# A change to a kernel

A Trainium2 kernel in raw Bass. Each change is traced through the code before it is run; then its result is given, and at the end why.

## The inputs

From the reference program:

~~~python
D_MODEL = 1024
BATCH = 1
SEQ = 512
DEPTH = 1
GRID_W = 64
N_HEADS = 8
HEAD_DIM = 64
ATTN_WIDTH = N_HEADS * HEAD_DIM
CONV_WIDTH = D_MODEL // 2
CONV_K = 3
WIN_ROWS_MAX = 8
WIN_COLS = 16
Q_COL_BLOCK = 16
KEY_COL_SPAN = 32
D_FF = 4 * D_MODEL
EPS = 1e-6
NEG_INF = -1e30
PROJ_SPLITS = [ATTN_WIDTH, ATTN_WIDTH, ATTN_WIDTH, CONV_WIDTH, CONV_WIDTH, CONV_WIDTH, D_MODEL]
PROJ_WIDTH = 3 * ATTN_WIDTH + 3 * CONV_WIDTH + 2 * D_MODEL
DEPTH_2 = 2
N_A_LAYERS = DEPTH_2 // 2
N_B_LAYERS = DEPTH_2 - N_A_LAYERS
D_FF_2 = 2816
RMS_EPS = 1e-6
RWKV_HEAD = 64
RWKV_HEADS = D_MODEL // RWKV_HEAD
DECAY_LORA = 64
AAA_LORA = 64
GATE_LORA = 128
GN_EPS = 64e-5
ATT_HEAD = 64
Q_HEADS = D_MODEL // ATT_HEAD
KV_HEADS = 4
GROUP = Q_HEADS // KV_HEADS
WINDOW = 128
BLOCK = 128
KV_WIDTH = KV_HEADS * ATT_HEAD
MASK_VALUE = -1e30
_drawn_inputs = setup_inputs
def setup_inputs(seed=0):
    out = dict(first_inputs(seed))
    for name, value in second_inputs(seed + 1).items():
        if name != "x":
            out[name + "_2"] = value
    return out
def setup_inputs(seed=0):
    import zlib
    import numpy as np
    out = dict(_drawn_inputs(seed))
    spreads = {}
    factors = {'q_norm_g': 8.0,
     'k_norm_g': 8.0,
     'rwkv_w1_2': 8.0,
     'rwkv_w2_2': 8.0,
     'rwkv_gn_b_2': 3.492,
     'attn_b_q_2': 8.0}
    for name, (base, spread) in spreads.items():
        noise = np.random.default_rng([zlib.crc32(name.encode()), seed]).standard_normal(out[name].shape)
        drawn = base * np.exp(spread * noise) if base else spread * noise
        out[name] = __import__('jax').numpy.asarray(drawn.astype(out[name].dtype))
    for name, factor in factors.items():
        out[name] = (out[name] * factor).astype(out[name].dtype)
    return out
~~~

## The kernel

This version passes the check below. Parts that the changes do not touch are left out, as marked.

~~~python
from contextlib import ExitStack
import numpy as np
from concourse import mybir
from concourse.alu_op_type import AluOpType as ALU
F32 = mybir.dt.float32
F32R = mybir.dt.float32r
ACT = mybir.ActivationFunctionType
AX_X = mybir.AxisListType.X
P = 128
T = 512
D = 1024
NT = D // P
# ... lines 13 to 16 left out
CH = 64
NCH = T // CH
# ... lines 19 to 37 left out
VEC = {}
# ... lines 39 to 53 left out
NCST = _c0
# ... lines 55 to 81 left out
def na_tables():
    r, cc = np.divmod(np.arange(P), 16)
    kr, kc = np.divmod(np.arange(256), 32)
    mask = np.zeros((P, 3, 256), np.float32)
    rel_r = kr[None, :] - r[:, None] + 7
    rel_c = np.zeros((P, 3, 256), np.int64)
    for n, j in enumerate((0, 1, 3)):
        q = 16 * j + cc
        key = NA_KEY0[j] + kc
# ... lines 91 to 101 left out
def build(nc, x_in, stream, vec_in, cst_in, spread_in, restart_in, bias_in, mask_in, swa_in,
          x_out):
    ctx = ExitStack()
    with ctx:
# ... lines 106 to 114 left out
        work = sb("work", [P, 24, T])
# ... lines 116 to 125 left out
        area = sb("area", [P, 32, T])
# ... lines 127 to 131 left out
        ps = ctx.enter_context(nc.psum_tensor("ps", [P, 8, 512], F32))
        spill = nc.dram_tensor("spill", [8, P, NT, T], F32).ap()
        R_, K_, V_, LW_, A_, G_, Y_, BON_ = range(8)
        S = {n: sem(n) for n in (
            "vecs_loaded", "consts_loaded", "x_loaded", "x2_loaded", "bias_loaded", "spread_loaded", "swa_loaded", "out_stored",
            "raw0_loaded", "raw1_loaded", "hi_made", "lo_made", "slab_mm", "banks0_free", "banks1_free",
            "half_mm", "half_out", "half_sq", "hi_half", "sq_made", "sq_added", "sum_mm", "mean_made", "root_made", "diag_made", "rstd_mm", "gdiag_made", "grstd_mm",
# ... lines 139 to 145 stand in the diff
            "job_mm", "dve_jobs", "act_jobs", "pe_waited",
            "g_loaded", "g7_loaded", "gn_sq", "gn_root", "gn_affine", "gn_recip", "gn_gated", "gn_hi", "gn_lo",
# ... lines 148 to 150 left out
        def c(name, a=0, n=None, p0=0, p1=P):
            n = n if n is not None else {"ident": 128, "ones": 128, "blk64": 128, "blk1": 128, "sel": 16}.get(name, 64)
            return cst[p0:p1, CST[name] + a:CST[name] + a + n]
# ... lines 154 to 162 left out
        spread, rows16, restart = yflat[:, 0:1024], yflat[0:16, 1024:1536], yflat[:, 1536:2048]
# ... lines 164 to 167 left out
        sinks = cst[:, NCST - 16:NCST]
        p_buf = yflat[:, 0:2056].rearrange("p (b h k) -> p b h k", b=4, h=2)
        pt_buf = yflat[:, 2056:3080].rearrange("p (b h a k) -> p b h a k", b=2, h=2, a=2)
        swa_mask = work[:, 18:20, :].rearrange("p k t -> p (k t)")[:, 0:514].rearrange("p (b k) -> p b k", b=2)
        NEG_MAX, SUM, MAX, RECIP = 12, 16, 20, 24
        KEYS = (256, 257)
        def tiny(at, t, count=2):
            return small[:, at + 2 * (t % count):at + 2 * (t % count) + 2]
# ... lines 176 to 196 left out
        made = 0
# ... lines 198 to 207 left out
        made = 0
# ... lines 209 to 216 left out
        SCORE_BANKS = (6, 0)
        TURN_BANKS = (4, 2)
        STEPS = (16, 32)
# ... lines 220 to 223 left out
        kkc, rk_sums = yflat[:, 3080:3592], yflat[:, 3592:3720]
        gn_var, gn_root, gn_rstd = yflat[:, 3720:3728], yflat[:, 3728:3736], yflat[:, 3736:3744]
# ... lines 226 to 234 stand in the diff
            if name in BY_TILE:
                return area[:, BY_TILE[name] + 8 * (m % 2), :]
            if name == "v":
# ... lines 238 to 267 stand in the diff
                    ORDER.append((kind, m + late))
                if m == NT - 1 and late == 0 and kind in SPLIT_AFTER:
                    ORDER.append(("split", SPLIT_AFTER[kind]))
        TURNS = {}
        for n in range(len(ORDER) - 1):
            kinds = (ORDER[n][0], ORDER[n + 1][0])
            if kinds in BESIDE:
                TURNS[ORDER[n], ORDER[n + 1]] = BESIDE[kinds]
        ORDER += LAST
# ... lines 277 to 318 stand in the diff
            k = work[64 * h:64 * h + 64, 4 + t // 4, :].rearrange("p (r c) -> p r c", c=64)
            return [k[:, :, NA_KEY0[t % 4]:NA_KEY0[t % 4] + 32]]
# ... lines 321 to 370 left out
        def _(pool):
# ... lines 372 to 375 left out
            def split(first, end):
# ... lines 377 to 389 left out
            def rwkv_pool():
                pool.wait_ge(S["v_spilled"], 64)
                for m in range(1, NT):
                    K, R, b = rw("K", m), rw("R", m), rw("b", m)
# ... lines 394 to 425 left out
            def softmax(a):
                g0, steps = 16 * a, STEPS[a]
# ... lines 428 to 433 left out
                        nc.gpsimd.tensor_copy(vb_buf[:, t % 2, :].rearrange("p (r c) -> p r c", c=32), v).then_inc(S["at_vblk"], 1)
# ... lines 435 to 465 left out
        def _(pe):
            mm = nc.tensor.matmul
# ... lines 468 to 561 left out
            def ffn(f):
                for cn, kt in enumerate(FFN_CHUNKS):
                    key, first = f"ffn{f}_{cn}", FIRST[f"ffn{f}_in{cn}"]
# ... lines 565 to 576 left out
            def attention(a, q_of, k_of, v_of):
                g0, steps = 16 * a, STEPS[a]
                for t in range(steps + 4):
                    if a == 1 and t == 3:
                        pe.wait_ge(banks_free[1], FIRST["o2"] // 2)
# ... lines 582 to 591 stand in the diff
                        inst.then_inc(S["at_s"], 1)
                        if t < 4:
                            stay_warm(1, bank=5 if a else 4)
                    if 3 <= t <= steps + 2:
                        u = t - 3
                        if a == 0:
                            if u:
                                pe.wait_ge(S["at_vtok"], u)
                            pe.wait_ge(S["at_vblk"], u + 1)
# ... lines 601 to 603 left out
                            inst.then_inc(S["at_vt"], 1)
                        pe.wait_ge(S["at_p"], g0 + u + 1)
# ... lines 606 to 611 left out
                        inst.then_inc(S["at_pt"], 1)
                    if t >= 4:
                        u = t - 4
                        pe.wait_ge(S["at_ptsb"], g0 + u + 1)
                        if a == 0:
                            pe.wait_ge(S["at_vtok"], u + 1)
                        if u:
                            pe.wait_ge(S["at_osb"], g0 + u)
                        for h in range(2):
                            for part in range(2):
                                v = vt_buf[:, u % 2, part, 64 * h:64 * h + 64] if a == 0 else v_of(u, h, part)
                                inst = mm(ps[64 * h:64 * h + 64, 3, 0:128], v, pt_buf[:, u % 2, h, part, :],
                                          start=(part == 0), stop=(part == 1))
# ... lines 625 to 633 stand in the diff
                    inst = mm(out[64 - a:128 - a] if crossed else out[a:b], lhs[a:b], rhs[a:b], start=start, stop=stop)
                return inst
# ... lines 636 to 639 left out
            def rwkv_steps(kind, m):
                chunk = lambda tile, n: tile[:, 64 * n:64 * n + 64]
# ... lines 642 to 655 left out
                if kind == "gx":
                    for t in range(4):
                        for h in range(2):
                            inst = mm(out[64 * h:64 * h + 64, 128 * t:128 * t + 128],
                                      gn_rstd[:, 2 * t + h:2 * t + h + 1].broadcast_to([P, 64]), c("ident"), start=True, stop=True)
                    yield inst
                    return
# ... lines 663 to 668 stand in the diff
                        inst = by_head(half, chunk(rw("KabT", m), n), before_turns(chunk(rw("X", m), n), int(kind[2])))
                    elif kind[:2] == "LX":
                        y = before_turns(chunk(rw("LY" + kind[2], m), n), int(kind[2]))
# ... lines 672 to 678 left out
                    else:
                        names = PRODUCTS[kind]
                        for i in range(0, len(names), 2):
# ... lines 682 to 687 stand in the diff
                    inst = product(s, m, k, hid_hi, work_r, end, begin)
                return inst
            def output_step(kind, k):
                pe.wait_ge(S["gn_lo"], SPLITS.index(k) + 1)
# ... lines 692 to 699 stand in the diff
                seen = {}
                def made(name, count):
                    if seen.get(name, 0) < count:
                        pe.wait_ge(S[name], count)
                        seen[name] = count
                def ready(kind, m):
                    if kind == "gs":
                        pe.wait_ge(S["gn_sq"], m + 1)
                    if kind == "gx":
                        pe.wait_ge(S["gn_recip"], m + 1)
# ... lines 710 to 716 stand in the diff
                    if kind == "bonus":
# ... lines 718 to 732 stand in the diff
                    if alone:
                        ready(*second)
                    while left + others:
                        for n in range(min(ones, left)):
                            inst = next(one)
                            left -= 1
                            if not left:
                                inst.then_inc(S["job_mm"], 1)
                        for n in range(min(twos, others)):
                            inst = next(two)
                            others -= 1
                            if not others:
                                inst.then_inc(S["job_mm"], 1)
# ... lines 746 to 843 left out
                    slabs(FIRST[name], 4, hi, lo, begin=1)
# ... lines 845 to 858 stand in the diff
            out_products(0, 7, end=True).then_inc(S["slab_mm"], 1)
# ... lines 860 to 871 left out
            inst.then_inc(S["vtok_mm"], 1)
# ... lines 873 to 879 left out
        def _(act):
            af = nc.scalar.activation
# ... lines 882 to 968 left out
            def ffn(f, free=None, x_ready=None):
                if f != 2:
                    pre(f"ffn{f}_pre", free, x_ready)
                for cn, n in enumerate(FFN_CHUNKS):
                    first = FIRST[f"ffn{f}_in{cn}"]
                    key = f"ffn{f}_{cn}"
# ... lines 975 to 993 left out
                        post_slabs(f"ffn{f}_post", first + n, head=last_pair)
# ... lines 995 to 1008 stand in the diff
                        if u >= 2:
                            act.wait_ge(S["at_o"], u - 1)
                        nc.scalar.copy(vt_buf[:, u % 2, :, :], ps[:, 5, 0:256].rearrange("p (a k) -> p a k", a=2)).then_inc(S["at_vtok"], 1)
                    if 3 <= t <= steps + 2:
                        u = t - 3
                        act.wait_ge(S["at_pt"], g0 + u + 1)
                        if u >= 2:
# ... lines 1016 to 1021 stand in the diff
                    if k < NT:
# ... lines 1023 to 1025 left out
                        af(scratch[:, k % 2, :], u_now(k), ACT.Copy, scale=omu[:, NT * MIX[j] + k:NT * MIX[j] + k + 1]).then_inc(S["t_made"], 1)
                    if k == 0:
                        wait()
                    if k:
                        e = NT * j + k - 1
                        act.wait_ge(S["mix_made"], e + 1)
                        nc.scalar.copy(dst[:, k - 1, :], scratch[:, 2 + (k - 1) % 2, :]).then_inc(S["mix_hi"], 1)
# ... lines 1033 to 1101 left out
            def keys(m):
# ... lines 1103 to 1105 left out
                af(kkc, IN_K, ACT.Copy, scale=vec("k_k", m)).then_inc(S["kkc_made"], 1)
                act.wait_ge(S["a_loaded"], 16 * (m + 1))
                af(rw("K", m), in_a(m), ACT.Identity, scale=vec("k_a", m), bias=oma[:, m:m + 1]).then_inc(S["at_made"], 1)
            def decays(m):
                act.wait_ge(S["cum_made"], m + 1)
                af(grown[:, :, 1:65], cum.rearrange("p (n t) -> p n t", t=CH), ACT.Exp, scale=-DECAY).then_inc(S["grown_made"], 1)
                act.wait_ge(S["grown_made"], m + 1)
                af(cum, cum, ACT.Exp, scale=DECAY).then_inc(S["inv_made"], 1)
            def rwkv_act_jobs():
                for kind, m in ORDER:
                    if kind == "LY0":
                        act.wait_ge(S["job_mm"], JOB[kind, m])
# ... lines 1118 to 1124 stand in the diff
                    if kind == "sq":
                        act.wait_ge(S["dve_jobs"], OUT["y", m][1])
                        if m:
                            act.wait_ge(S["job_mm"], JOB["gs", m - 1])
                        af(gn_square, work[:, m, :], ACT.Square).then_inc(S["gn_sq"], 1)
                    if kind == "gq":
                        act.wait_ge(S["dve_jobs"], OUT["gs", m][1])
                        if m:
                            act.wait_ge(S["gn_recip"], m)
                        af(gn_root, gn_var, ACT.Sqrt).then_inc(S["gn_root"], 1)
                    if kind == ("gq" if m < NT - 1 else "scale"):
                        act.wait_ge(S["dve_jobs"], OUT["bonus", m][1])
                        af(work[:, 8 + m, :], work[:, 8 + m, :], ACT.Identity, bias=vec("gn_b", m)).then_inc(S["gn_affine"], 1)
                    if kind == "split":
# ... lines 1139 to 1155 stand in the diff
            nc.scalar.copy(w_hi[:, 0, :], w_raw[:, 0, :]).then_inc(S["hi_made"], 1)
            for k in range(NT):
                if k % 4 == 0:
                    act.wait_ge(S["x2_loaded"] if k else S["x_loaded"], 16)
                af(act_hi[:, k, :], x[:, k, :], ACT.Copy, scale=vec(GAIN["first"], k)).then_inc(S["uhi_made"], 1)
# ... lines 1161 to 1165 left out
            act.dma_start(spread[0:16, :], spread_in).then_inc(S["spread_loaded"], 16)
            def square_qk(i, s):
                for n in (s, 2 + s):
                    act.wait_ge(banks_free[s], 4 + n // 2)
                    af(pairs(area)[:, 8 + n // 2 * 4 + s], pairs(work)[:, n], ACT.Square).then_inc(S["qk_sq"], 1)
# ... lines 1171 to 1235 left out
        def _(dve):
# ... lines 1237 to 1239 left out
            copy = nc.vector.tensor_copy
            def add_squares(name, n):
                sq = pairs(squares(name))
# ... lines 1243 to 1286 left out
            def post_slabs(name, first, body):
# ... lines 1288 to 1297 left out
                sq = squares(name)
# ... lines 1299 to 1301 left out
            def post(name, factor):
                norm(name, factor, added=True)
                for k in range(NT + 3):
# ... lines 1305 to 1309 left out
                    elif k < NT and k % 2 and name in PRE_AFTER:
                        beside = ps[:, 2 + k // 2 % 2, :]
# ... lines 1312 to 1332 left out
            def ffn(f):
                if f != 2:
                    pre(f"ffn{f}_pre")
                for cn, n in enumerate(FFN_CHUNKS):
                    first, key = FIRST[f"ffn{f}_in{cn}"], f"ffn{f}_{cn}"
                    with dve.Fori(0, n // 2) as i:
# ... lines 1339 to 1341 left out
                        dve.wait_ge(S["gate_made"], i + (GATE_STEPS[key] + 1))
                        scaled(work[:, 8:10, :], 0).then_inc(banks_free[0], 1)
                        dve.drain()
                        dve.wait_ge(S["slab_mm"], i * 2 + (first + 2))
                        tt(banks(2), banks(2), work[:, 8:10, :], ALU.mult).then_inc(S["prod_made"], 1)
                        dve.wait_ge(S["hid_hi_made"], i + (PAIR_STEPS[key] + 1))
                        tt(pairs(hid_lo)[:, i], banks(2), pairs(hid_hi)[:, i].bitcast(F32), ALU.subtract).then_inc(banks_free[1], 1)
                    first += n
                    if cn == 0:
                        slabs(first, 4, lambda i, s: copy(pairs(ybuf)[:, i * 2 + s], banks(2 * s)).then_inc(banks_free[s], 1))
                    elif cn == 1:
                        slabs(first, 4, add_to(ybuf))
                    else:
                        post_slabs(f"ffn{f}_post", first, lambda at, p: tt(ybuf[:, at, 0:T], p, ybuf[:, at, 0:T], ALU.add))
# ... lines 1356 to 1361 stand in the diff
                        if t >= 4:
                            dve.wait_ge(S["at_pt"], g0 + t - 3)
                        for h in range(2):
# ... lines 1365 to 1370 stand in the diff
                            dve.wait_ge(S["at_exp"], g0 + t - 1)
                        ts(tiny(NEG_MAX, t), tiny(MAX, t), -1.0, None, ALU.mult).then_inc(S["at_max"], 1)
                    if 1 <= t <= steps:
                        u = t - 1
                        dve.wait_ge(S["at_exp"], g0 + u + 1)
                        if u >= 4:
                            dve.wait_ge(S["at_p"], g0 + u - 3)
                        nc.vector.reciprocal(tiny(RECIP, u, 4), tiny(SUM, u)).then_inc(S["at_recip"], 1)
                    if t >= 4:
                        u = t - 4
                        tile, j = divmod(u, 4)
                        dve.wait_ge(S["at_o"], g0 + u + 1)
                        copy(work[:, tile, 128 * j:128 * j + 128], ps[:, 3, 0:128]).then_inc(S["at_osb"], 1)
            def rwkv_dve():
# ... lines 1385 to 1433 left out
                post_slabs("mixer0_post", FIRST["rwkv_o"], lambda at, p: copy(ybuf[:, at, 0:T], p))
                post("mixer0_post", 1.0)
            def chunks(tile):
# ... lines 1437 to 1442 stand in the diff
                    dve.wait_ge(S["prep_done"], m)
                nc.vector.tensor_tensor_scan(cum, restart, IN_LW, 0.0, ALU.mult, ALU.add).then_inc(S["cum_made"], 1)
            def products_0():
                K, R, b = rw("K", 0), rw("R", 0), rw("b", 0)
# ... lines 1447 to 1449 left out
                dve.drain()
                tt(rw("rk", 0), IN_R, K, ALU.mult)
                dve.wait_ge(S["grown_made"], 1)
                tt(chunks(R), chunks(IN_R), grown[:, :, 1:65], ALU.mult).then_inc(S["rk_made"], 1)
# ... lines 1454 to 1456 left out
                dve.wait_ge(S["job_mm"], JOB["spread", 0])
                tt(kkc, kkc, ps[:, BANK["spread", 0], :], ALU.mult).then_inc(S["dve_jobs"], 1)
                dve.drain()
                tt(b, kkc, in_a(0), ALU.mult)
                tt(chunks(rw("KK", 0)), chunks(kkc), grown[:, :, 0:64], ALU.mult)
                dve.drain()
                tt(b, b, cum, ALU.mult).then_inc(S["prep_done"], 1)
# ... lines 1464 to 1470 stand in the diff
                            w = work[:, m, :]
                            dve.wait_ge(S["gn_sq"], NT)
# ... lines 1473 to 1480 left out
                    if kind == "gr":
                        dve.wait_ge(S["gn_root"], m + 1)
                        if m:
                            dve.wait_ge(S["job_mm"], JOB["gx", m - 1])
                        nc.vector.reciprocal(gn_rstd, gn_root).then_inc(S["gn_recip"], 1)
                        continue
                    if kind == "split":
                        dve.wait_ge(S["gn_hi"], SPLITS.index(m) + 1)
                        tt(work_r[:, m, :], work[:, m, :], hid_hi[:, m, :].bitcast(F32), ALU.subtract).then_inc(S["gn_lo"], 1)
                        continue
                    dve.wait_ge(S["job_mm"], JOB[kind, m])
                    if kind == "gs":
                        if m:
                            dve.wait_ge(S["gn_root"], m)
                        ts(gn_var, ps[:, 7, 128:136], GN_EPS, None, ALU.add).then_inc(S["dve_jobs"], 1)
                        continue
                    if kind[0] == "S" and kind != "spread":
                        n = int(kind[1])
# ... lines 1499 to 1504 stand in the diff
                    if kind == "gx":
                        w = work[:, m, :]
                        if m == NT - 1:
                            dve.drain()
                            inst = tt(w, w, p, ALU.mult)
                            dve.drain()
                            tt(w, w, work[:, 8 + m, :], ALU.add).then_inc(S["gn_gated"], 1)
                        else:
# ... lines 1513 to 1523 stand in the diff
                        inst = tt(chunks(rw("X", m)), chunks(rw("X", m)), mask("eye"), ALU.add)
                    elif kind[:2] == "LY":
# ... lines 1526 to 1529 left out
                    elif kind[:2] == "LX":
                        x_even = before_turns(rw("X", m), level)
                        inst = tt(x_even, half, x_even, ALU.add)
# ... lines 1533 to 1551 stand in the diff
            nc.vector.memset(spare[:], 1.0).then_inc(S["spare_set"], 1)
            dve.wait_ge(S["vecs_loaded"], 16)
# ... lines 1554 to 1675 left out
            for s in range(2):
                dve.wait_ge(S["slab_mm"], FIRST["kv"] + s + 1)
                at = VEC["b_kv"] + 2 * s
# ... lines 1679 to 1702 left out
    def put(name, w, width=256, tiles=None):
# ... lines 1704 to 1748 left out
def kernel(**inputs):
# ... lines 1750 to 1752 left out
    mask, rel_r, rel_c = na_tables()
    rpb = a["rpb"][0]
    bias = np.stack([rpb[:, rel_r, rel_c[:, n, :]] for n in range(3)], 2).transpose(1, 0, 2, 3)
# ... lines 1756 to 1770 left out
~~~

## The check

Each version is built for the chip and then run in the instruction-level simulator with its race detector on. The run must end, and the outputs must be finite and agree with the reference within bounds. A version can fail by a data race, a semaphore race, a deadlock, NaN or inf, wrong values, a read of memory that it has not written, or a refusal by the build. The simulator fills memory that was never written with NaN and refuses most reads of bytes that still belong to an earlier tile.

## Change 1, to the kernel above

~~~diff
--- before.py
+++ after.py
@@ -139,7 +139,7 @@
             "u_made", "uhi_made", "ulo_made", "uhi2_made", "ulo2_made", "t_scaled", "x_made", "x_end", "x_beside", "spare_set",
             "gate_scaled", "gate_made", "prod_made", "hid_hi_made", "sig_made", "tile_made", "merged_hi", "merged_made", "branch_made", "conv_done",
             "qk_sq", "qk_sum", "qk_mean", "qk_root", "qk_recip", "qk_bcast", "qk_done",
-            "at_s", "at_added", "at_max", "at_exp", "at_recip", "at_p", "at_pt", "at_ptsb", "at_vblk", "at_vt", "at_vtok", "at_o", "at_osb", "vtok_mm", "vtok_out",
+            "at_s", "at_added", "at_max", "at_exp", "at_recip", "at_p", "at_pt", "at_ptsb", "at_vblk", "at_vt", "at_vtok", "at_o", "at_osb", "at_sink", "vtok_mm", "vtok_out",
             "t_made", "mix_made", "mix_hi", "mix_lo", "lora_mm", "lora_lo", "lora_out", "lora_g_out", "spilled",
             "v_spilled", "lw_loaded", "a_loaded", "r_loaded", "k_loaded", "v_loaded", "kk_sq", "kk_sum", "kk_max", "kk_root", "kk_recip",
             "cum_made", "kkc_made", "at_made", "grown_made", "inv_made", "rkw_made", "rk_made", "prep_done",
@@ -226,9 +226,9 @@
         gn_square = work[:, 23, :]
         def gate(m):
             return work[:, 22 if m < NT - 1 else 21, :]
-        BY_TILE = {"R": 16, "KK": 17, "b": 18, "K": 19, "rk": 20, "dg": 21}
-        SHARED = {"KabT": 0, "KakT": 1, "Kv": 2, "RkT": 3, "RbT": 4, "X": 5, "kT": 8, "bT": 9, "vT": 10, "KKT": 11,
-                  "W": 12, "U": 13, "M": 14, "Q": 15, "C": 30, "S": 31}
+        BY_TILE = {"R": 16, "KK": 17, "dg": 18, "b": 19, "K": 20, "rk": 21}
+        SHARED = {"KabT": 0, "KakT": 1, "W": 1, "KKT": 2, "Kv": 3, "U": 3, "kT": 4, "X": 5, "RkT": 12, "vT": 13, "M": 14, "Q": 15,
+                  "C": 30, "S": 31}
         def in_a(m):
             return scratch[:, 3, :] if m % 2 == 0 else work[:, 21, :]
         def rw(name, m):
@@ -238,30 +238,36 @@
                 return area[:, 22 + m % 2, :]
             if name == "XT":
                 return area[:, 6 + m % 2, :]
+            if name in ("bT", "RbT"):
+                return area[:, 8 + 2 * (m % 2) + (name == "RbT"), :]
             if name[:2] == "LY":
                 return work[:, 16 + int(name[2]), :]
             return area[:, SHARED[name], :]
+        def rw_side_by_side(name, m, count):
+            at = {"R": BY_TILE["R"] + 8 * (m % 2), "KKT": SHARED["KKT"], "bT": 8 + 2 * (m % 2)}[name]
+            return area[:, at:at + count, :]
         def before_turns(tile, level):
             return tile.rearrange("p (a b s) -> p a b s", b=2, s=2 << level)[:, :, 0, :]
         def after_turns(tile, level):
             return tile.rearrange("p (a b s) -> p a b s", b=2, s=2 << level)[:, :, 1, :]
         def state_of(n):
             return rw("C", 0)[:, 0:64] if n == 1 else rw("S", 0)[:, 64 * n:64 * n + 64]
-        ROUND = [("W", -1), ("KakT", 0), ("U", -1), ("KKT", 0), ("gs", -2), ("LY0", 0), ("M", -1), ("C", -1), ("LX0", 0), ("gq", -2),
-                 ("LT0", 0), ("Q", -1), ("S1", -1), ("LY1", 0), ("Yo", -1), ("S2", -1), ("gr", -2), ("LX1", 0), ("kT", 0), ("S3", -1),
-                 ("LT1", 0), ("bT", 0), ("S4", -1), ("LY2", 0), ("vT", 0), ("gx", -2), ("spread", 1), ("S5", -1), ("LX2", 0), ("RkT", 0),
-                 ("LT2", 0), ("RbT", 0), ("S6", -1), ("LY3", 0), ("bonus", 0), ("Kv", 0), ("LX3", 0), ("LT3", 0), ("LY4", 0),
-                 ("y", -1), ("KabT", 1), ("sq", -1), ("LT4", 0), ("X", 1)]
-        BESIDE = {("W", "KakT"): (0, 1, 1), ("U", "KKT"): (0, 1, 1), ("LY0", "M"): (0, 1, 1), ("C", "LX0"): (4, 1, 2), ("LT0", "Q"): (0, 1, 1),
-                  ("LY1", "Yo"): (0, 2, 1), ("LX1", "kT"): (0, 1, 1), ("LT1", "bT"): (0, 1, 1), ("LY2", "vT"): (0, 1, 1),
-                  ("LX2", "RkT"): (0, 1, 1), ("LT2", "RbT"): (0, 1, 1), ("y", "KabT"): (0, 1, 1), ("LT4", "X"): (0, 1, 1)}
-        CROSSED = ("kT", "bT", "vT", "KKT", "KabT", "X", "KakT", "RkT", "RbT", "M", "Q", "C", "Yo")
-        SPLIT_AFTER = {"kT": 1, "bT": 2, "RkT": 3, "LY3": 4, "LT3": 0}
-        LAST = [("W", 7), ("U", 7), ("gs", 6), ("out", 1), ("gq", 6), ("M", 7), ("split", 5), ("C", 7), ("gr", 6), ("out", 2), ("S1", 7),
-                ("Q", 7), ("scale", 7), ("S2", 7), ("gx", 6), ("S3", 7), ("Yo", 7), ("S4", 7), ("outa", 3), ("S5", 7), ("outb", 3),
+        ROUND = [("WU", -1), ("KKT", 0), ("gs", -2), ("LY0", 0), ("gq", -2), ("MQ", -1), ("LX0", 0), ("C", -1), ("LT0", 0), ("S1", -1),
+                 ("LY1", 0), ("Yo", -1), ("gr", -2), ("S2", -1), ("K0", 0), ("LX1", 0), ("S3", -1), ("K1", 0), ("LT1", 0), ("gx", -2),
+                 ("S4", -1), ("LY2", 0), ("vT", 0), ("spread", 1), ("S5", -1), ("LX2", 0), ("LT2", 0), ("bonus", 0), ("S6", -1), ("LY3", 0),
+                 ("Kv", 0), ("LX3", 0), ("LT3", 0), ("LY4", 0), ("b0", 1), ("y", -1), ("sq", -1), ("LT4", 0), ("b1", 1), ("X", 1)]
+        BESIDE = {("WU", "KKT"): (0, 1, 1), ("MQ", "LX0"): (3, 1, 2), ("C", "LT0"): (0, 1, 1), ("LY1", "Yo"): (0, 2, 1),
+                  ("K0", "LX1"): (0, 1, 2), ("K1", "LT1"): (0, 1, 2), ("LY2", "vT"): (0, 1, 1), ("b0", "y"): (0, 1, 2), ("LT4", "b1"): (0, 2, 1)}
+        STEPS_OF = {"y": 7, "K0": 4, "K1": 4, "b0": 4, "b1": 4}
+        RESULTS = {"WU": ("W", "U"), "MQ": ("M", "Q"), "K0": ("KakT0", "RkT0", "kT0"), "K1": ("KakT1", "RkT1", "kT1"),
+                   "b0": ("KabT0", "RbT0", "bT0"), "b1": ("KabT1", "RbT1", "bT1")}
+        CROSSED = ("kT", "bT", "vT", "KKT", "KabT", "X", "KakT", "RkT", "RbT", "MQ", "C", "Yo", "K0", "K1", "b0", "b1")
+        SPLIT_AFTER = {"vT": 1, "LX2": 2, "bonus": 3, "LY3": 4, "LT3": 0}
+        LAST = [("WU", 7), ("gs", 6), ("out", 1), ("gq", 6), ("MQ", 7), ("split", 5), ("C", 7), ("gr", 6), ("out", 2), ("S1", 7),
+                ("scale", 7), ("S2", 7), ("gx", 6), ("S3", 7), ("Yo", 7), ("S4", 7), ("outa", 3), ("S5", 7), ("outb", 3),
                 ("S6", 7), ("outa", 4), ("y", 7), ("sq", 7), ("split", 6), ("outb", 4), ("out", 0), ("gs", 7), ("gq", 7), ("gr", 7), ("out", 5),
                 ("gx", 7), ("split", 7), ("out", 6)]
-        ORDER = [("spread", 0), ("KabT", 0), ("X", 0)]
+        ORDER = [("spread", 0), ("b0", 0), ("b1", 0), ("X", 0)]
         for m in range(NT):
             for kind, late in ROUND:
                 if 0 <= m + late < NT:
@@ -277,42 +283,54 @@
         SPLITS = [tile for kind, tile in ORDER if kind == "split"]
         FIRST_OUT = 1
         NO_JOB = ("sq", "gq", "gr", "scale", "split", "out", "outa", "outb")
-        BY_ACT = ("kT", "bT", "vT", "KKT", "Kv", "W", "U", "C", "Yo")
-        NEEDS = {"W": ("LT4", "KKT"), "U": ("LT4", "Kv"), "M": ("W", "bT"), "C": ("U", "kT", "vT", "bT"), "Q": ("W", "RbT"), "gs": ("y",),
-                 "Yo": ("U", "vT", "RkT", "RbT"), "Kv": ("KakT", "vT"), "S1": ("M", "C"), "y": ("S6", "Q"), "LY0": ("KabT", "X")}
+        BY_ACT = ("kT0", "kT1", "bT0", "bT1", "vT", "KKT", "Kv", "W", "U", "C", "Yo")
+        NEEDS = {"WU": ("LT4", "KKT", "Kv"), "MQ": ("W", "bT1", "RbT1"), "C": ("U", "kT1", "vT", "bT1"), "gs": ("y",),
+                 "Yo": ("U", "vT", "RkT1", "RbT1"), "Kv": ("KakT1", "vT"), "S1": ("M", "C"), "y": ("S6", "Q"), "LY0": ("KabT1", "X")}
         for n in range(2, 7):
             NEEDS[f"S{n}"] = (f"S{n - 1}",)
         for n in range(5):
-            NEEDS[f"LX{n}"] = (f"LY{n}", f"LT{n - 1}" if n else "KabT")
-            NEEDS[f"LT{n}"] = (f"LY{n}", f"LT{n - 1}" if n else "KabT")
+            NEEDS[f"LX{n}"] = (f"LY{n}", f"LT{n - 1}" if n else "KabT1")
+            NEEDS[f"LT{n}"] = (f"LY{n}", f"LT{n - 1}" if n else "KabT1")
             if n:
                 NEEDS[f"LY{n}"] = (f"LX{n - 1}",)
-        JOB, OUT, BANK, BANK_BEFORE = {}, {}, {}, {}
+        def results_of(kind):
+            return RESULTS.get(kind, (kind,))
+        JOB, OUT, BANK, BANKS_BEFORE = {}, {}, {}, {}
         counts = {"dve_jobs": 0, "act_jobs": 0}
         in_bank = {}
-        turn = 4
-        jobs = 0
-        last_turn = False
+        used = [1, 1, 1, 1, 0, 0, 0]
+        free_from = 0
+        jobs = 1
         for job in ORDER:
             if job == LAST[0]:
-                last_turn = True
+                free_from = 2
             if job[0] in NO_JOB:
                 continue
-            engine = "act_jobs" if job[0] in BY_ACT else "dve_jobs"
-            counts[engine] += 1
+            JOB[job] = jobs
             jobs += 1
-            JOB[job], OUT[job] = jobs, (engine, counts[engine])
+            for part in results_of(job[0]):
+                engine = "act_jobs" if part in BY_ACT else "dve_jobs"
+                counts[engine] += 1
+                OUT[part, job[1]] = (engine, counts[engine])
             if job[0][0] == "S" or job[0] == "gs":
                 continue
-            if last_turn:
-                BANK[job] = 2 + turn % 5 if job[0] != "gx" else 4 + job[1] % 2
-            else:
-                BANK[job] = turn % 7
-            turn += 1
-            if BANK[job] in in_bank:
-                BANK_BEFORE[job] = in_bank[BANK[job]]
-            in_bank[BANK[job]] = job
+            wide = 2 if job[0] in RESULTS else 1
+            b = min(range(free_from, 8 - wide), key=lambda b: (max(used[b:b + wide]), b))
+            BANK[job] = b
+            BANKS_BEFORE[job] = [in_bank[a] for a in range(b, b + wide) if a in in_bank]
+            for a in range(b, b + wide):
+                used[a], in_bank[a] = jobs, job
         LAST_IN_BANK = dict(in_bank)
+        def wide_result(part, kind, m):
+            b = BANK[kind, m]
+            n = results_of(kind).index(part)
+            if kind in ("WU", "MQ"):
+                return ps[:, b:b + 2, :].rearrange("p x (n c) -> p (x n) c", c=128)[:, :, 64 * n:64 * n + 64]
+            n = {"R": 0, "K": 1, "k": 2, "b": 2}[part[0]]
+            return ps[:, b:b + 2, 0:384].rearrange("p x (y c) -> p x y c", c=192)[:, :, :, 64 * n:64 * n + 64]
+        def half_tile(part, m):
+            at = 256 * int(part[-1])
+            return rw(part[:-1], m)[:, at:at + 256].rearrange("p (x y c) -> p x y c", x=2, c=64)
         def na_q(t, h):
             return work[64 * h:64 * h + 64, t // 4, 128 * (t % 4):128 * (t % 4) + 128]
         def na_k(t, h):
@@ -582,10 +600,10 @@
                     if t < steps:
                         if t >= 2:
                             pe.wait_ge(S["at_added"], g0 + t - 1)
+                        elif a == 1:
+                            pe.wait_ge(S["at_sink"], t + 1)
                         for h in range(2):
                             out = ps[:, SCORE_BANKS[t % 2] + h, :]
-                            if a == 1 and t % 4 < 2:
-                                mm(out[:, 256:257], c("ident"), sinks[:, 2 * (t // 4) + h:2 * (t // 4) + h + 1], start=True, stop=True)
                             for part, keys in enumerate(k_of(t, h)):
                                 n = 256 // len(k_of(t, h))
                                 inst = mm(out[:, n * part:n * part + n], q_of(t, h), keys, start=True, stop=True)
@@ -625,9 +643,9 @@
                         inst.then_inc(S["at_o"], 1)
             def waited():
                 pe.sem_inc(S["pe_waited"], 1)
-            PRODUCTS = {"kT": ("K", "dg"), "bT": ("b", "dg"), "vT": ("v", None), "KKT": ("KK", None), "KabT": ("b", "KK"), "X": ("KK", "b"),
-                        "KakT": ("K", "KK"), "RkT": ("K", "R"), "RbT": ("b", "R"), "Kv": ("KakT", "vT"), "W": ("XT", "KKT"), "U": ("XT", "Kv"),
-                        "M": ("W", "bT"), "Q": ("W", "RbT"), "C": ("kT", "vT", "bT", "U"), "Yo": ("vT", "RkT", "U", "RbT")}
+            PRODUCTS = {"vT": ("v", None), "KKT": ("KK", None), "X": ("KK", "b"), "Kv": ("KakT", "vT"),
+                        "C": ("kT", "vT", "bT", "U"), "Yo": ("vT", "RkT", "U", "RbT")}
+            WIDE = {"WU": ("XT", "KKT", 2), "MQ": ("W", "bT", 2), "K0": ("K", "R", 3), "K1": ("K", "R", 3), "b0": ("b", "R", 3), "b1": ("b", "R", 3)}
             def by_head(out, lhs, rhs, start=True, stop=True, crossed=False):
                 for a in (0, 64):
                     b = a + 64
@@ -663,6 +681,16 @@
                 if kind == "bonus":
                     yield mm(out, rk_sums, rw("rk", m), start=True, stop=True)
                     return
+                if kind in WIDE:
+                    name, beside, count = WIDE[kind]
+                    width = 64 * count
+                    per_bank = 512 // width
+                    first = 4 if kind in ("K1", "b1") else 0
+                    for n in range(STEPS_OF.get(kind, NCH)):
+                        at = BANK[kind, m] + n // per_bank, width * (n % per_bank)
+                        rhs = rw_side_by_side(beside, m, count)[:, :, 64 * (first + n):64 * (first + n) + 64]
+                        yield by_head(ps[:, at[0], at[1]:at[1] + width], chunk(rw(name, m), first + n), rhs, crossed=kind in CROSSED)
+                    return
                 for n in range(NCH):
                     half = out[:, 32 * n:32 * n + 32]
                     if kind[:2] == "LY":
@@ -682,6 +710,11 @@
                             rhs = c("cen" if kind == "vT" else "eye") if names[i + 1] is None else chunk(rw(names[i + 1], m), n)
                             inst = by_head(chunk(out, n), chunk(rw(names[i], m), n), rhs, start=(i == 0), stop=(i + 2 == len(names)), crossed=kind in CROSSED)
                     yield inst
+            def emptied(b):
+                kind, m = LAST_IN_BANK[b]
+                for part in results_of(kind):
+                    engine, count = OUT[part, m]
+                    pe.wait_ge(S[engine], count)
             def out_products(s, k, begin=False, end=False):
                 pe.wait_ge(S["gn_lo"], SPLITS.index(k) + 1)
                 for m in range(2):
@@ -692,8 +725,7 @@
                 if k == FIRST_OUT:
                     slab_start(FIRST["rwkv_o"], 0, 0)
                     for b in range(2):
-                        engine, count = OUT[LAST_IN_BANK[b]]
-                        pe.wait_ge(S[engine], count)
+                        emptied(b)
                 for m in ((0, 1) if kind == "out" else (0,) if kind == "outa" else (1,)):
                     product(0, m, k, hid_hi, work_r, False, k == FIRST_OUT)
             def rwkv_pe(begin, end):
@@ -710,7 +742,7 @@
                     if kind == "spread":
                         pe.wait_ge(S["kk_recip"], 1)
                         pe.wait_ge(S["kkc_made"], m + 1)
-                    if kind == "KabT":
+                    if kind == "b0":
                         pe.wait_ge(S["prep_done"], m + 1)
                     if kind == "vT":
                         pe.wait_ge(S["v_loaded"], 16 * (m + 1))
@@ -718,15 +750,16 @@
                         pe.wait_ge(S["rkw_made"], m + 1)
                     for need in NEEDS.get(kind, ()):
                         made(*OUT[need, m])
-                    if (kind, m) in BANK_BEFORE:
-                        made(*OUT[BANK_BEFORE[kind, m]])
+                    for last, tile in BANKS_BEFORE.get((kind, m), ()):
+                        for part in results_of(last):
+                            made(*OUT[part, tile])
                     waited()
                 def in_turn(first, second, alone, ones, twos):
                     ready(*first)
                     if not alone:
                         ready(*second)
                     one, two = rwkv_steps(*first), rwkv_steps(*second)
-                    left, others = 7 if first[0] == "y" else 8, 8
+                    left, others = STEPS_OF.get(first[0], NCH), STEPS_OF.get(second[0], NCH)
                     for n in range(alone):
                         next(one)
                         left -= 1
@@ -845,14 +878,13 @@
             slab(FIRST["v"], 1, 0, act_hi, act_lo)
             slab(FIRST["v"], 1, 1, act_hi, act_lo, middle=lambda: rwkv_pe(0, 1))
             stay_warm(6, bank=7)
-            rwkv_pe(1, 3)
+            rwkv_pe(1, 2)
             pe.wait_ge(banks_free[0], FIRST["rwkv_o"] // 2)
             pe.wait_ge(banks_free[1], FIRST["rwkv_o"] // 2)
-            rwkv_pe(3, len(ORDER))
+            rwkv_pe(2, len(ORDER))
             slab_start(FIRST["rwkv_o"], 0, 1)
             for b in (2, 3):
-                engine, count = OUT[LAST_IN_BANK[b]]
-                pe.wait_ge(S[engine], count)
+                emptied(b)
             order = (1, 2, 3, 4, 0, 5, 6, 7)
             for k in order[:2]:
                 out_products(1, k, k == FIRST_OUT)
@@ -995,14 +1027,6 @@
             def attention(a):
                 g0, steps = 16 * a, STEPS[a]
                 for t in range(steps + 3):
-                    if t < steps:
-                        act.wait_ge(S["at_max"], g0 + t + 1)
-                        if t >= 2:
-                            act.wait_ge(S["at_recip"], g0 + t - 1)
-                        for h in range(2):
-                            p = p_buf[:, t % 4, h, 0:KEYS[a]]
-                            inst = af(p, p, ACT.Exp, bias=tiny(NEG_MAX, t)[:, h:h + 1], accum_out=tiny(SUM, t)[:, h:h + 1])
-                        inst.then_inc(S["at_exp"], 1)
                     if a == 0 and 3 <= t <= steps + 2:
                         u = t - 3
                         act.wait_ge(S["at_vt"], u + 1)
@@ -1016,6 +1040,14 @@
                             act.wait_ge(S["at_o"], g0 + u - 1)
                         nc.scalar.copy(pt_buf[:, u % 2, :, :, :],
                                        ps[:, TURN_BANKS[u % 2], :].rearrange("p (h a k) -> p h a k", h=2, a=2)).then_inc(S["at_ptsb"], 1)
+                    if t < steps:
+                        act.wait_ge(S["at_max"], g0 + t + 1)
+                        if t >= 2:
+                            act.wait_ge(S["at_recip"], g0 + t - 1)
+                        for h in range(2):
+                            p = p_buf[:, t % 4, h, 0:KEYS[a]]
+                            inst = af(p, p, ACT.Exp, bias=tiny(NEG_MAX, t)[:, h:h + 1], accum_out=tiny(SUM, t)[:, h:h + 1])
+                        inst.then_inc(S["at_exp"], 1)
             def mix(j, wait):
                 dst = hid_hi if j in (1, 4) else act_hi
                 for k in range(NT + 1):
@@ -1118,7 +1150,7 @@
                         af(rk_sums, c("blk1"), ACT.Copy, scale=vec("r_k", m)).then_inc(S["rkw_made"], 1)
                         if m + 1 < NT:
                             keys(m + 1)
-                    if kind == "LX0" and m + 1 < NT:
+                    if kind == "LY1" and m + 1 < NT:
                         decays(m + 1)
                     if kind == "LY0" and m + 1 == NT:
                         hi_next(FIRST["rwkv_o"], 0, 0)
@@ -1139,17 +1171,24 @@
                         act.wait_ge(S["gn_gated"], m + 1)
                         act.wait_ge(S["dve_jobs"], OUT["Q", NT - 2][1])
                         nc.scalar.copy(hid_hi[:, m, :], work[:, m, :]).then_inc(S["gn_hi"], 1)
-                    if kind not in BY_ACT:
+                    if kind in NO_JOB:
                         continue
-                    act.wait_ge(S["job_mm"], JOB[kind, m])
-                    p = ps[:, BANK[kind, m], :]
-                    if kind == "U":
-                        inst = af(rw("U", m), p, ACT.Copy, scale=-1.0)
-                    elif kind == "Yo":
-                        inst = nc.scalar.copy(work[:, m, :], p)
-                    else:
-                        inst = nc.scalar.copy(rw(kind, m), p)
-                    inst.then_inc(S["act_jobs"], 1)
+                    for part in results_of(kind):
+                        if part not in BY_ACT:
+                            continue
+                        act.wait_ge(S["job_mm"], JOB[kind, m])
+                        if part == "W":
+                            inst = nc.scalar.copy(rw("W", m).rearrange("p (n t) -> p n t", t=CH), wide_result(part, kind, m))
+                        elif part == "U":
+                            inst = af(rw("U", m).rearrange("p (n t) -> p n t", t=CH), wide_result(part, kind, m), ACT.Copy, scale=-1.0)
+                        elif kind in RESULTS:
+                            act.wait_ge(S["dve_jobs"], OUT[results_of(kind)[1], m][1])
+                            inst = nc.scalar.copy(half_tile(part, m), wide_result(part, kind, m))
+                        elif kind == "Yo":
+                            inst = nc.scalar.copy(work[:, m, :], ps[:, BANK[kind, m], :])
+                        else:
+                            inst = nc.scalar.copy(rw(kind, m), ps[:, BANK[kind, m], :])
+                        inst.then_inc(S["act_jobs"], 1)
             act.wait_ge(S["spare_set"], 1)
             act.wait_ge(S["vecs_loaded"], 16)
             act.wait_ge(raw_loaded[0], 16)
@@ -1356,6 +1395,12 @@
                 post(f"ffn{f}_post", 0.5)
             def attention(a, heads_bias):
                 g0, steps = 16 * a, STEPS[a]
+                def sinks_of(t):
+                    b = SCORE_BANKS[t % 2]
+                    return copy(ps[:, b:b + 2, 256:257], sinks[:, 2 * (t // 4):2 * (t // 4) + 2].unsqueeze(2))
+                if a == 1:
+                    for t in range(2):
+                        sinks_of(t).then_inc(S["at_sink"], 1)
                 for t in range(steps + 4):
                     if t < steps:
                         dve.wait_ge(S["at_s"], g0 + t + 1)
@@ -1365,6 +1410,9 @@
                             inst = nc.vector.tensor_tensor_reduce(p_buf[:, t % 4, h, 0:KEYS[a]], ps[:, SCORE_BANKS[t % 2] + h, 0:KEYS[a]],
                                                                   heads_bias(t)[:, h, :], 1.0, 2 * MASKED, ALU.add, ALU.max,
                                                                   tiny(MAX, t)[:, h:h + 1])
+                        if a == 1 and t + 2 < steps and (t + 2) % 4 < 2:
+                            dve.drain()
+                            inst = sinks_of(t + 2)
                         inst.then_inc(S["at_added"], 1)
                         dve.drain()
                         if t >= 2:
@@ -1437,6 +1485,8 @@
                 return tile.rearrange("p (n t) -> p n t", t=CH)
             def mask(name):
                 return c(name).unsqueeze(1).broadcast_to([P, NCH, 64])
+            def mask4(name):
+                return c(name).unsqueeze(1).unsqueeze(1).broadcast_to([P, 2, 2, 64])
             def scan(m):
                 dve.wait_ge(S["lw_loaded"], 16 * (m + 1))
                 if m:
@@ -1464,7 +1514,7 @@
             def rwkv_dve_jobs():
                 dve.wait_ge(S["v_spilled"], 64)
                 for kind, m in ORDER[1:]:
-                    if kind in BY_ACT or kind in ("gq", "out", "outa", "outb"):
+                    if kind in BY_ACT or kind in ("WU", "gq", "out", "outa", "outb"):
                         continue
                     if kind == "sq":
                         if m == NT - 1:
@@ -1499,6 +1549,23 @@
                         inst = tt(state_of(n + 1), ps[:, 7, 64 * (n % 2):64 * (n % 2) + 64], rw("C", m)[:, 64 * n:64 * n + 64], ALU.add)
                         inst.then_inc(S["dve_jobs"], 1)
                         continue
+                    if kind == "MQ":
+                        tt(chunks(rw("M", m)), chunks(rw("dg", m)), wide_result("M", kind, m), ALU.subtract).then_inc(S["dve_jobs"], 1)
+                        tt(chunks(rw("Q", m)), chunks(rw("R", m)), wide_result("Q", kind, m), ALU.subtract).then_inc(S["dve_jobs"], 1)
+                        continue
+                    if kind in RESULTS:
+                        for part in results_of(kind):
+                            if part in BY_ACT:
+                                continue
+                            p = wide_result(part, kind, m)
+                            if part[:4] == "KabT":
+                                tt(half_tile("XT" + part[-1], m), p, mask4("firstT"), ALU.mult)
+                            inst = tt(half_tile(part, m), p, mask4("strict" if part[0] == "K" else "incl"), ALU.mult)
+                            if part == "KabT1":
+                                dve.drain()
+                                inst = tt(chunks(rw("XT", m)), chunks(rw("XT", m)), mask("eye"), ALU.add)
+                            inst.then_inc(S["dve_jobs"], 1)
+                        continue
                     p = ps[:, BANK[kind, m], :]
                     level = int(kind[2]) if kind[0] == "L" else None
                     half = p[:, 0:256].rearrange("p (a s) -> p a s", s=2 << level) if kind[0] == "L" else None
@@ -1513,11 +1580,6 @@
                             inst = stt(out=w, in0=w, scalar=vec("gn_g", m), in1=p, op0=ALU.mult, op1=ALU.mult)
                     elif kind == "spread":
                         inst = tt(kkc, kkc, p, ALU.mult)
-                    elif kind == "KabT":
-                        tt(chunks(rw("XT", m)), chunks(p), mask("firstT"), ALU.mult)
-                        tt(chunks(rw("KabT", m)), chunks(p), mask("strict"), ALU.mult)
-                        dve.drain()
-                        inst = tt(chunks(rw("XT", m)), chunks(rw("XT", m)), mask("eye"), ALU.add)
                     elif kind == "X":
                         tt(chunks(rw("X", m)), chunks(p), mask("first"), ALU.mult)
                         dve.drain()
@@ -1533,19 +1595,13 @@
                     elif kind[:2] == "LT":
                         x_odd = after_turns(rw("XT", m), level)
                         inst = tt(x_odd, half, x_odd, ALU.add)
-                    elif kind == "M":
-                        inst = tt(rw("M", m), rw("dg", m), p, ALU.subtract)
-                    elif kind == "Q":
-                        inst = tt(rw("Q", m), rw("R", m), p, ALU.subtract)
                     elif kind == "y":
                         dve.wait_ge(S["act_jobs"], OUT["Yo", m][1])
                         inst = tt(work[:, m, 64:T], p[:, 64:T], work[:, m, 64:T], ALU.add)
-                    elif kind == "bonus":
+                    else:
                         inst = tt(work[:, 8 + m, :], p, rw("v", m), ALU.mult)
-                    else:
-                        inst = tt(chunks(rw(kind, m)), chunks(p), mask("strict" if kind == "KakT" else "incl"), ALU.mult)
                     inst.then_inc(S["dve_jobs"], 1)
-                    if kind == "LY0" and m + 1 < NT:
+                    if kind == "LT0" and m + 1 < NT:
                         scan(m + 1)
             for q in range(2):
                 nc.vector.memset(ybuf[:, 4:8, q * (T + 1):q * (T + 1) + 1], 0.0)
~~~

### Trace

1. The diff, in order.
   - Semaphore list: adds `at_sink`.
   - `area` map: new `BY_TILE` and `SHARED`; W shares tile 1 with KakT, U shares tile 3 with Kv. bT/RbT sit at 8,9 or 10,11. Adds `rw_side_by_side`.
   - Job tables: `ROUND`, `BESIDE`, `STEPS_OF`, `RESULTS`, `CROSSED`, `SPLIT_AFTER`, `LAST`, and the first entries of `ORDER`.
   - `BY_ACT`, `NEEDS`, the PSUM bank allocator (one or two banks of 0..6), `BANKS_BEFORE`, `wide_result`, `half_tile`.
   - PE attention: sink matmuls removed, wait on `at_sink` for t < 2.
   - PE RWKV: `PRODUCTS`, `WIDE`, `emptied`, `ready`, `in_turn` counts, `rwkv_pe(1, 2)`.
   - ACT: exp moved after the copies of a trip; `decays` moved to LY1; results handled by part.
   - DVE: `sinks_of`, `mask4`, MQ and wide results, `scan` moved to LT0.

2. Area map. Does the side-by-side operand pick the right tiles? `{"R": BY_TILE["R"] + 8 * (m % 2), "KKT": SHARED["KKT"], "bT": 8 + 2 * (m % 2)}`. For m=0 and count 3 it takes 16, 17, 18, which are R, KK, dg; for m=1 it takes 24, 25, 26. KKT with count 2 gives tiles 2, 3, which are KKT and Kv. bT with count 2 gives 8, 9, which are bT and RbT. `wide_result` uses offset 0 for R, 1 for KabT/KakT, 2 for kT/bT, matching that order. The map agrees.

3. Does W over KakT lose data? Kv(m) reads KakT, and WU(m) is a later job. ACT writes W after `act.wait_ge(S["job_mm"], JOB[kind, m])`. The Trainium skill's tensor page says matmuls complete in program order, so Kv is done by then. K0(m+1) comes after MQ(m), the reader of W, so DVE's next KakT write waits long enough. U over Kv: WU reads Kv, then ACT writes U; Kv(m+1) follows Yo(m), the last reader of U. Both close, provided each count of `job_mm` stands for its own job.

4. Bank widths. For WU and MQ, width is 128 and per_bank is 4, so steps 0..3 use the first bank and steps 4..7 the second, 512 columns each. `wide_result` merges 2 banks into 8 chunks of 128 and takes 64 at 64n. For K0 and b0, width is 192, per_bank is 2, and 4 steps cover two banks at 0..383. `range(free_from, 8 - wide)` ends at b=5 for wide 2, so bank 7 stays for the S steps. The sizes fit.

5. New operands. `sinks_of` writes float32 to PSUM from SBUF on DVE, a legal write. DVE's wide reads take one PSUM input each. Three-dimensional moving operands were already used through `before_turns`. No refusal shows in the printed lines.

6. Sink timing. For a=1 the first two copies raise `at_sink` to 1 and 2; PE waits for t+1 at t=0,1. At DVE trip t=2, t+2=4 and 4 % 4 < 2, so the sink of step 4 goes into bank 6,7 after a drain and before `at_added`. PE's step 4 waits for `at_added` of g0+3, that increment. It closes there. Column 256 lies outside the score matmuls' 0:256. Bank users before a=1 stand partly in omitted lines.

7. Job numbers. `jobs = 1`, and `JOB[job] = jobs` is set, but is jobs still raised once per job? The unchanged line `jobs += 1` is now followed by `JOB[job] = jobs`, so with a start of 1 spread 0 would be 2. The diff must be read exactly: `counts[engine] += 1` before `jobs += 1` is the removed line, `jobs += 1` is context, and `JOB[job] = jobs` is added after it.

8. That needs correction against the hunk's marks. The hunk reads `-            engine = ...`, `-            counts[engine] += 1`, then context `jobs += 1`, in whose place `+            JOB[job] = jobs` is printed before it: "continue", then `JOB[job] = jobs`, then `jobs += 1`. So spread 0 is 1, b0 is 2, b1 is 3, X is 4. The numbering matches one increment per job.

9. Interleaving: does the earlier job of each pair increment first? In `in_turn`, `left, others = STEPS_OF.get(first[0], NCH), STEPS_OF.get(second[0], NCH)`, and NCH is 512 / 64 = 8.
   - WU/KKT (0,1,1): 8 and 8, first ends ahead in round 8.
   - C/LT0: the same.
   - LY1/Yo (0,2,1): LY1 ends in round 4, Yo has 4 left.
   - K0/LX1 (0,1,2): 4 and 8; in round 4 K0 ends, then LX1.
   - K1/LT1: the same.
   - LY2/vT: first ahead.
   - b0/y (0,1,2): 4 and 7; round 4 ends b0, then y.
   - LT4/b1 (0,2,1): 8 and 4; round 4 ends LT4, then b1.

10. MQ/LX0 is `(3, 1, 2)`. MQ has no entry in `STEPS_OF`, so 8 steps. Three run alone: left 5, others 8. Round 1: 4 and 6. Round 2: 3 and 4. Round 3: 2 and 2. Round 4: 1 and 0. LX0 reaches `if not others: inst.then_inc(S["job_mm"], 1)` while MQ still has step 7 to issue. Round 5 issues it and increments again. The removed pair C/LX0 had 4 alone, giving left 4 and the right order, so the arithmetic of this loop does depend on that number.

11. Who relies on the count? JOB[MQ, m-1] is one below JOB[LX0, m], since they are adjacent in `ROUND` and no split stands between them. The increment from LX0's last matmul therefore raises `job_mm` to JOB[MQ]. DVE executes `dve.wait_ge(S["job_mm"], JOB[kind, m])`, then `tt(chunks(rw("M", m)), chunks(rw("dg", m)), wide_result("M", kind, m), ...)`, which reads all 8 chunks in both banks. Chunk 7 lies in the second bank at columns 384:512, written by MQ's step 7 after the increment.

12. Does another wait order that read? Ahead of MQ on DVE stands LY0(m), with a lower job count; nothing waits for JOB[LX0] before the M read. The pair first occurs at m=1 (MQ of tile 0 with LX0 of tile 1). The PE write and DVE read of one bank and quadrant are unordered; the Trainium skill's PSUM page calls such an overlap a collision with wrong data.

13. Remaining places. ACT kT waits for the DVE result of the same bank (`OUT[results_of(kind)[1], m]`), so ACT and DVE do not meet on K0's banks at that copy. `scan` at LT0 precedes `decays` at LY1, so no cycle appears. All increments of `job_mm` come from PE in a fixed order, so the fault is in what the count means, not in competing increments.

14. Forecast: the unordered access of step 11 occurs on every schedule where ordering is checked, from m=1 on. Nothing certain stands before it. A data race on the second MQ bank is expected; wrong values would only follow from it.

Verdict before the run: it fails with a data race (chance of passing: 4 in 100).

### Result

The version failed with a data race.

~~~text
PsumBankConflict: PSUM bank conflict (core 0): DVE READ(ps) and the earlier PE WRITE(ps) both use PSUM bank 1, partitions 0-31, and nothing orders them: the earlier instruction is PE instruction #5900 and engine DVE is only synchronized with PE instructions through #5898.
Prior Instruction I-6041 :  PE Matmult out=[dt.float32@ps_set+896:[[4096, 64], [1, 128]]] in=[dt.float32@area_set+1053120:[[16384, 64], [512, 2], [1, 64]], dt.float32@area_set+1049536:[[16384, 64], [1, 64]]] start_tensor_calc=True stop_tensor_calc=True tile_size=(64, 64) tile_position=(64, 0)  update:S[job_mm]++1
Current Instruction I-18555 : DVE TensorTensor wait:S[job_mm]>=32 out=[dt.float32@area_set+7168:[[16384, 128], [1, 512]]] in=[dt.float32@area_set+9216:[[16384, 128], [1, 512]], dt.float32@ps_set:[[4096, 128], [128, 8], [1, 64]]] op=AluOpType.subtract  update:S[dve_jobs]++1
~~~

## Trying a fix

Steps 10 to 12 found this fault. PE #5900, writing ps+896 in bank 1, is MQ's chunk 7; the DVE subtract reads M's eight chunks after `job_mm` >= 32, which reaches only #5898. The number 3 in `("MQ", "LX0")` must be 4, so MQ increments first.

~~~diff
--- before.py
+++ after.py
@@ -257,5 +257,5 @@
                  ("S4", -1), ("LY2", 0), ("vT", 0), ("spread", 1), ("S5", -1), ("LX2", 0), ("LT2", 0), ("bonus", 0), ("S6", -1), ("LY3", 0),
                  ("Kv", 0), ("LX3", 0), ("LT3", 0), ("LY4", 0), ("b0", 1), ("y", -1), ("sq", -1), ("LT4", 0), ("b1", 1), ("X", 1)]
-        BESIDE = {("WU", "KKT"): (0, 1, 1), ("MQ", "LX0"): (3, 1, 2), ("C", "LT0"): (0, 1, 1), ("LY1", "Yo"): (0, 2, 1),
+        BESIDE = {("WU", "KKT"): (0, 1, 1), ("MQ", "LX0"): (4, 1, 2), ("C", "LT0"): (0, 1, 1), ("LY1", "Yo"): (0, 2, 1),
                   ("K0", "LX1"): (0, 1, 2), ("K1", "LT1"): (0, 1, 2), ("LY2", "vT"): (0, 1, 1), ("b0", "y"): (0, 1, 2), ("LT4", "b1"): (0, 2, 1)}
         STEPS_OF = {"y": 7, "K0": 4, "K1": 4, "b0": 4, "b1": 4}
~~~

With four steps alone, four MQ and eight LX0 steps remain, so both end in round 4 with MQ ahead. Its increment then completes its own job number, and the other pairs already end in order. All 8 steps of each job are still issued and no wait changes. The remaining risk is a fault hidden so far: tile reuse in the left-out pool code, or the first sink copies meeting earlier users of banks 6, 7, 0 and 1. Chance of passing: 80 in 100.

The patched version passed the check.

The run confirms that nothing checked after this race fails; the patched version was not run on a chip. The patch cures the fault by restoring job order, and adds no wait. It gives up one step of the overlap, since LX0 now starts after four MQ steps. The try says that the number must be 4, which is too strict: four is the smallest lead that keeps the order here, and five would keep it too, with less overlap. Another place to mend is `in_turn`, which could hold the second job's last step until the first has issued its own.

## Why change 1 failed

The rule comes from the code: `job_mm` is one count for all jobs, so a count stands for its job only if jobs finish in `ORDER`. Before the change the pair `("C", "LX0"): (4, 1, 2)` kept that order by its lead of four.

The hazard is real on a chip: the Trainium skill's PSUM page makes a PE write beside a DVE read of one bank and quadrant an error with wrong data. Whether the two would meet in time was not run.

The trace in hindsight. The forecast was right, and by the real cause. Steps 10 to 12 decided it, and they hold.

Step 7 misreads the diff where it says "`jobs += 1` is now followed by `JOB[job] = jobs`". The assignment precedes the increment, as step 8 corrects. Counting from spread 0 as 1 makes MQ of tile 0 job 32, the count in the message's wait.

The result bears out step 12: nothing else ordered the read. The pass of the patched version settles for the simulator the doubt of step 6 over earlier bank users in left-out lines. The trace named no second fault, and none appeared.

To carry over. When jobs share one completion counter, waits name a job by its number in it, and the jobs' steps are interleaved, count the rounds of each pair by hand and check that the job with the lower number issues its last step, and its increment, first. Recount whenever a pair is formed anew or its lead changes.
